# A change to a kernel

A Trainium2 kernel in raw Bass. Each change is traced through the code before it is run; then its result is given, and at the end why.

## The inputs

From the reference program:

~~~python
D_MODEL = 2048
BATCH = 1
SEQ = 256
DEPTH = 1
DEC_BATCH = 8
DEC_SEQ = 1
PAST_LEN = 2048
PAGE_SIZE = 128
D_MIX = D_MODEL
D_HGRN = D_MIX // 2
HGRN_DK = 128
HGRN_DV = 128
HGRN_HEADS = D_HGRN // HGRN_DV
D_FORGET = HGRN_HEADS * HGRN_DK
D_POOL = D_MIX - D_HGRN
POOL_WINDOWS = (2, 4, 8, 16)
N_POOL = len(POOL_WINDOWS)
D_PG = D_POOL // N_POOL
POOL_BUF = max(POOL_WINDOWS) - 1
D_IN = 2 * D_FORGET + 2 * D_HGRN + D_POOL
D_FF = -(-(8 * D_MODEL) // (3 * 256)) * 256
PLE_DIM = 256
CHUNK = 16
EPS = 1e-6
kernel_name = "hymba_hgrn2_multiscale_pool_decoder"
_drawn_inputs = setup_inputs
def setup_inputs(seed: int = 0) -> dict:
    key = jax.random.key(seed)
    ks = jax.random.split(key, 20)
    f32 = jnp.float32
    def nrm(k, shape, scale):
        return jax.random.normal(k, shape, f32) * scale
    def gain(k, shape):
        return 1.0 + 0.02 * jax.random.normal(k, shape, f32)
    return {
        'x_prompt': nrm(ks[0], (BATCH, SEQ, D_MODEL), 1.0),
        'x_sample': nrm(ks[1], (DEC_BATCH, DEC_SEQ, D_MODEL), 1.0),
        'state_hgrn': nrm(ks[2], (DEPTH, DEC_BATCH, HGRN_HEADS, HGRN_DK, HGRN_DV), 0.5),
        'state_pool': nrm(ks[3], (DEPTH, DEC_BATCH, POOL_BUF, D_POOL), 1.0),
        'p_prompt': nrm(ks[4], (DEPTH, BATCH, SEQ, PLE_DIM), 1.0),
        'p_sample': nrm(ks[5], (DEPTH, DEC_BATCH, DEC_SEQ, PLE_DIM), 1.0),
        'g_mix': gain(ks[6], (DEPTH, D_MODEL)),
        'w_in': nrm(ks[7], (DEPTH, D_MODEL, D_IN), D_MODEL ** -0.5),
        'lb_logits': nrm(ks[8], (DEPTH, D_FORGET), 0.5),
        'g_head': gain(ks[9], (DEPTH, HGRN_DV)),
        'w_pool': nrm(ks[10], (DEPTH, N_POOL, D_PG, D_PG), D_PG ** -0.5),
        'pool_scale': gain(ks[11], (DEPTH, D_POOL)),
        'w_out': nrm(ks[12], (DEPTH, D_MIX, D_MODEL), D_MIX ** -0.5),
        'g_ffn': gain(ks[13], (DEPTH, D_MODEL)),
        'w_gate_up': nrm(ks[14], (DEPTH, D_MODEL, 2 * D_FF), D_MODEL ** -0.5),
        'w_down': nrm(ks[15], (DEPTH, D_FF, D_MODEL), D_FF ** -0.5),
        'w_ple': nrm(ks[16], (DEPTH, PLE_DIM, D_MODEL), PLE_DIM ** -0.5),
        'g_ple': gain(ks[17], (DEPTH, D_MODEL)),
        'w_ple_gate': nrm(ks[18], (DEPTH, D_MODEL, D_MODEL), D_MODEL ** -0.5),
        'g_final': gain(ks[19], (D_MODEL,)),
    }
def setup_inputs(seed=0):
    import zlib
    import numpy as np
    out = dict(_drawn_inputs(seed))
    spreads = {}
    factors = {'g_head': 7.106, 'pool_scale': 5.444, 'g_ffn': 4.746, 'g_ple': 7.438, 'g_final': 2.91}
    for name, (base, spread) in spreads.items():
        noise = np.random.default_rng([zlib.crc32(name.encode()), seed]).standard_normal(out[name].shape)
        drawn = base * np.exp(spread * noise) if base else spread * noise
        out[name] = __import__('jax').numpy.asarray(drawn.astype(out[name].dtype))
    for name, factor in factors.items():
        out[name] = (out[name] * factor).astype(out[name].dtype)
    return out
~~~

## The kernel

This version passes the check below. Parts that the changes do not touch are left out, as marked.

~~~python
from contextlib import ExitStack
import numpy as np
import concourse.bass as bass
from concourse import mybir
ALU = mybir.AluOpType
ACT = mybir.ActivationFunctionType
F32 = mybir.dt.float32
F16 = mybir.dt.float16
U8 = mybir.dt.uint8
P = 128
D = 2048
KT = D // P
SEQ = 256
NSAMP = 8
TOK = SEQ + NSAMP
HEADS = 8
DK = 128
PAIRS = HEADS // 2
WINDOWS = (2, 4, 8, 16)
POOL_BUF = max(WINDOWS) - 1
PLE = 256
DFF = 5632
FT = DFF // P
EPS = 1e-6
LEVELS = 8
COLS = 512
BLOCK_KT = 2
TPG = COLS // P
RAW_SLOTS = 4
HL_SLOTS = 8
AHEAD = 4
WSCALE = 1024.0
NSCALE = 8.0
# ... lines 34 to 41 left out
VEC_AT = {}
for _name, _n in VEC_ROWS:
    VEC_AT[_name] = (sum(n for _, n in VEC_ROWS[:len(VEC_AT)]), _n)
NVEC = sum(n for _, n in VEC_ROWS)
class Stage:
    def __init__(self, prev, groups, bpg, closed=False, vstep=None, after_pad=False, dmas=1):
        self.dmas = dmas
        self.groups, self.bpg, self.closed, self.after_pad = groups, bpg, closed, after_pad
# ... lines 50 to 58 left out
        self.t_end = self.t0 + TPG * closings
# ... lines 60 to 84 left out
S_IN = Stage(None, 10, 8)
S_POOL = Stage(S_IN, 1, 2, closed=True)
S_OUT = Stage(S_POOL, 4, 8)
S_PLE = Stage(S_OUT, 1, 4, closed=True)
S_FFN = Stage(S_PLE, DFF // 256, 8, dmas=2)
S_DOWN = Stage(S_FFN, 4, FT // BLOCK_KT, vstep=24)
S_GATE = Stage(S_DOWN, 4, 8, after_pad=True)
# ... lines 92 to 121 left out
def drain_of(name):
    return JOBS[JOB[name]][1], drained_value(JOB[name])
def build(nc, io):
    with ExitStack() as ctx:
        def sb(name, shape, dt=F32):
            return ctx.enter_context(nc.sbuf_tensor(name, shape, dt))
        def sem(name):
            return ctx.enter_context(nc.semaphore(name))
# ... lines 130 to 137 left out
        n_hi = nrm[:, 0:KT * TOK // 2].bitcast(F16).rearrange("p (k t) -> p k t", t=TOK)
        n_lo = nrm[:, KT * TOK // 2:].bitcast(F16).rearrange("p (k t) -> p k t", t=TOK)
        m_hi = mix[:, 0:KT * TOK // 2].bitcast(F16).rearrange("p (k t) -> p k t", t=TOK)
        m_lo = mix[:, KT * TOK // 2:].bitcast(F16).rearrange("p (k t) -> p k t", t=TOK)
        x_tok = xe[:, 0:2 * D].rearrange("p (a d) -> p a d", a=2)
        x_smp = xe[0:NSAMP, 2 * D:3 * D]
        e_all = xe[:, 0:KT * TOK].rearrange("p (k t) -> p k t", t=TOK)
# ... lines 145 to 148 left out
        pd_all = u_all
# ... lines 150 to 152 left out
        xn_tok = big[:, 0:2 * D].rearrange("p (a d) -> p a d", a=2)
        xn_smp = big[0:NSAMP, 2 * D:3 * D]
        ple_tok = big[:, 3 * D:3 * D + 2 * PLE].rearrange("p (a d) -> p a d", a=2)
        ple_smp = big[0:NSAMP, 3 * D + 2 * PLE:3 * D + 3 * PLE]
        vec_rows = big[0:NVEC, 3 * D + 3 * PLE:3 * D + 3 * PLE + P]
        junk = big[:, 4 * D:5 * D]
# ... lines 159 to 162 left out
        pd_hi = nrm[:, 0:HEADS * TOK // 2].bitcast(F16).rearrange("p (k t) -> p k t", t=TOK)
        pd_lo = nrm[:, HEADS * TOK // 2:HEADS * TOK].bitcast(F16).rearrange("p (k t) -> p k t", t=TOK)
# ... lines 165 to 180 left out
        o_tok = sb("o_tok", [P, HEADS, 2, P])
        gate_t = sb("gate_t", [P, TPG, TOK])
        a32 = sb("a32", [P, 2, TOK])
        tg32 = sb("tg32", [P, 2, TOK])
        ident = sb("ident", [P, P])
        ones = sb("ones", [P, P])
# ... lines 187 to 191 left out
        vec = sb("vec", [P, NVEC])
        gm8 = sb("gm8", [P, KT])
        gf8 = sb("gf8", [P, KT])
        gh8 = sb("gh8", [P, 1])
        ps8 = sb("ps8", [P, 8])
        lbt = sb("lbt", [P, 4, 8])
        nomlb = sb("nomlb", [P, 8])
        ss = sb("ss", [P, 3])
        rs = sb("rs", [P, 3])
        rt = sb("rt", [P, HEADS * 2])
        ss_o = sb("ss_o", [P, HEADS, 2])
        rs_o = sb("rs_o", [P, HEADS, 2])
# ... lines 204 to 206 left out
        pt_hi = sb("pt_hi", [P, 2, TOK], F16)
        pt_lo = sb("pt_lo", [P, 2, TOK], F16)
        u_last = o_tok[0:POOL_BUF + NSAMP, 4:8].rearrange("p h a v -> p (h a v)")
        h_sq, h_ssq = a32[:, 0, :], a32[:, 1, :]
        rstd_bc = gate_t[:, TPG - 1, :]
        acc = ctx.enter_context(nc.psum_tensor("acc", [P, TPG, 512], F32))
        wrk = ctx.enter_context(nc.psum_tensor("wrk", [P, JOB_BANKS, 512], F32))
        landed = [sem(f"landed{s}") for s in range(RAW_SLOTS)]
        hi_done, lo_done, used = sem("hi_done"), sem("lo_done"), sem("used")
        acc_done, acc_free = sem("acc_done"), sem("acc_free")
# ... lines 217 to 223 stand in the diff
        const_ready = sem("const_ready")
        sq_ready, mean_ready, rstd_ready, xn_ready = sem("sq_ready"), sem("mean_ready"), sem("rstd_ready"), sem("xn_ready")
        n_hi_ready, n_ready = sem("n_hi_ready"), sem("n_ready")
        lev_ready, zero_ready, kmask_ready = sem("lev_ready"), sem("zero_ready"), sem("kmask_ready")
        sf_ready, sf_out = sem("sf_ready"), sem("sf_out")
        pool_ready, pd_hi_ready, pd_ready = sem("pool_ready"), sem("pd_hi_ready"), sem("pd_ready")
        mix_tmp, mix_hi, mix_ready = sem("mix_tmp"), sem("mix_hi"), sem("mix_ready")
        ut_ready = sem("ut_ready")
        chain = sem("chain")
# ... lines 233 to 239 stand in the diff
            return (a32, tg32)[k % 4 // 2][:, k % 2, :]
        def y_out(eng, k, scaled):
            name = f"yt_{k}"
            eng.wait_ge(job_done, job_value(name))
# ... lines 244 to 247 left out
        def wait_tile(eng, st, i, n, j=0):
            name, value = st.tile_done(i, n, j)
            eng.wait_ge(named[name], value)
        def rows(ap):
            return ap.rearrange("o (k p) n -> p (o k) n", p=P)
        w_in, w_out, w_ple, w_down, w_gate = (rows(io[n]) for n in ("w_in", "w_out", "w_ple", "w_down", "w_ple_gate"))
# ... lines 254 to 257 left out
        def _(sp):
            def load(st, i, j, src, first=False):
                if not first:
                    sp.wait_ge(lo_done, st.block(i, j) - st.raw_before(i, j) + 1)
                s = st.raw_slot(j)
                dst = raw[:, s, :]
                if st.dmas == 2:
                    dst = dst.rearrange("p (k s n) -> p k s n", k=BLOCK_KT, s=2)
                    for half in range(2):
                        sp.dma_start(dst[:, :, half, :], src[:, :, half, :]).then_inc(landed[s], 16)
                    return
                if len(src.shape) == 3:
                    dst = dst.rearrange("p (k n) -> p k n", k=src.shape[1])
                elif len(src.shape) == 4:
                    dst = dst.rearrange("p (g k n) -> p g k n", g=src.shape[1], k=src.shape[2])
# ... lines 273 to 282 stand in the diff
                for j in range(8):
                    load(S_IN, i, j, std(w_in)(i, j))
            for i in range(G_MAIN, S_IN.groups):
                for j in range(8):
# ... lines 287 to 295 stand in the diff
                for j in range(8):
                    load(S_FFN, i, j, gate_up(i, j))
            with sp.Fori(0, S_DOWN.groups) as i:
                for j in range(S_DOWN.bpg):
# ... lines 300 to 318 left out
        def _(pool):
            links = [0]
            def link(ins):
                links[0] += 1
                ins.then_inc(pool_chain, 1)
                pool.wait_ge(pool_chain, links[0])
# ... lines 325 to 330 stand in the diff
            pool.dma_start(io["new_pool_sample"][0, :, 0:POOL_BUF - 1, :], io["state_pool"][0, :, 1:POOL_BUF, :])\
                .then_inc(buf_stored, 16)
            def windows(gs):
                for g in gs:
                    w = WINDOWS[g]
                    u = u_all[:, 2 * g:2 * g + 2, 0:SEQ]
                    src, m, n = u, 1, 0
                    while m < w:
# ... lines 339 to 341 left out
                        src, m, n = dst, 2 * m, n + 1
# ... lines 343 to 348 left out
            for p in range(PAIRS):
                if p == 2:
                    pool.wait_ge(drained["act"], drain_of("ut_1")[1])
                    pool.dma_start(io["new_pool_prompt"][0, 0, :, :], u_last[0:POOL_BUF, :]).then_inc(buf_stored, 16)
                    pool.dma_start(io["new_pool_sample"][0, :, POOL_BUF - 1, :], u_last[POOL_BUF:, :]).then_inc(buf_stored, 16)
# ... lines 354 to 360 stand in the diff
                        k_mask, kv_smp[:, h % 2, :].unsqueeze(1).to_broadcast([4 * NSAMP, NSAMP, P]),
                        delta[:].unsqueeze(2).to_broadcast([4 * NSAMP, NSAMP, P]),
                        ALU.mult).then_inc(kmask_ready, 1)
                    if p >= 2 and h % 2 == 0:
                        pool.wait_ge(job_done, job_value("ut_1"))
# ... lines 366 to 378 left out
            for k in range(KT):
                if k >= 4:
                    pool.wait_ge(n_ready, k - 3)
                nc.gpsimd.tensor_tensor(ntmp(k), h_all[:, k, :], rstd_bc, ALU.mult).then_inc(xn_ready, 1)
            pool.wait_ge(esq_ready, 1)
            n = KT // 2
            while n:
                step = nc.gpsimd.tensor_tensor(e_sq[:, 0:n * TOK], e_sq[:, 0:n * TOK], e_sq[:, n * TOK:2 * n * TOK], ALU.add)
                if n > 1:
                    link(step)
# ... lines 389 to 394 stand in the diff
                act.wait_ge(landed[st.raw_slot(j)], 16 * st.landed(i, j))
                b = st.block(i, j)
                if not (isinstance(b, int) and b < HL_SLOTS):
                    act.wait_ge(used, b - st.hl_before(i, j) + 1)
                nc.scalar.activation(hi[:, st.hl_slot(j), :], raw[:, st.raw_slot(j), :], ACT.Copy,
                                     scale=WSCALE).then_inc(hi_done, 1)
# ... lines 401 to 404 left out
            def group(st, i, evac, nxt=None, between=None):
                for j in range(AHEAD, st.bpg):
                    split(st, i, j)
                    if between and j == AHEAD + 1:
                        between()
                if nxt is None:
                    for j in range(AHEAD):
                        split(st, i + 1, j)
                else:
                    for j in range(min(AHEAD, nxt.bpg)):
                        split(nxt, 0, j)
# ... lines 416 to 453 stand in the diff
            with act.Fori(4, G_MAIN) as i:
                group(S_IN, i, lambda: None)
            for p in range(PAIRS):
                i = G_MAIN + p
# ... lines 458 to 476 left out
                for h in range(2):
                    for a in range(2):
                        nc.scalar.activation(gate_t[:, 2 * h + a, 0:P], o_ps[:, h, a, :], ACT.Square,
                                             accum_out=ss_o[:, 2 * p + h, a:a + 1])
# ... lines 481 to 488 left out
                act.wait_ge(drained["act"], drain_of(f"sf_{p}")[1])
                act.dma_start(io["new_hgrn_prompt"][0, 0, 2 * p:2 * p + 2].rearrange("h d v -> d h v"), s_final[:])\
                    .then_inc(sf_out, 16)
                if p == 1:
                    for n in range(2):
                        wait_job(f"ut_{n}")
# ... lines 495 to 518 stand in the diff
                    .then_inc(mix_hi, 1)
            for k in range(KT // 2, KT):
                x_tile(k)
            with act.Fori(0, S_OUT.groups - 1) as i:
                group(S_OUT, i, lambda: None)
            group(S_OUT, S_OUT.groups - 1, lambda: None, S_PLE)
            act.wait_ge(acc_free, S_PLE.t0)
            for j in range(4):
                split(S_FFN, 0, j)
                for n in range(TPG):
# ... lines 529 to 545 stand in the diff
            group(S_DOWN, S_DOWN.groups - 1, lambda: None, S_GATE)
            group(S_GATE, 0, lambda: gates(S_GATE, 0, range(TPG), C_H))
            with act.Fori(1, S_GATE.groups - 1) as i:
                group(S_GATE, i, lambda: gates(S_GATE, i, range(TPG), C_H))
            last = S_GATE.groups - 1
# ... lines 551 to 557 stand in the diff
                y_out(act, k, lambda out, src, scale: nc.scalar.activation(out, src, ACT.Copy, scale=scale))
        @block.vector
        def _(dve):
            links = [0]
            stt, ts, tt = nc.vector.scalar_tensor_tensor, nc.vector.tensor_scalar, nc.vector.tensor_tensor
            def link(ins):
                if isinstance(ins, str):
                    dve.wait_ge(drained["dve"], drain_of(ins)[1])
                    return
                links[0] += 1
                ins.then_inc(chain, 1)
                dve.wait_ge(chain, links[0])
            def split(st, i, j):
                dve.wait_ge(hi_done, st.block(i, j) + 1)
                stt(lo[:, st.hl_slot(j), :], raw[:, st.raw_slot(j), :], WSCALE, hi[:, st.hl_slot(j), :],
                    ALU.mult, ALU.subtract).then_inc(lo_done, 1)
            def group(st, i, evac, nxt=None, between=None):
                later = [(st, i, j) for j in range(AHEAD, st.bpg)]
                later += [(st, i + 1, j) for j in range(AHEAD)] if nxt is None else \
                    [(nxt, 0, j) for j in range(min(AHEAD, nxt.bpg))]
                for n, s in enumerate(later):
                    split(*s)
                    if between:
                        between(n)
                evac()
            def wait_job(name):
                dve.wait_ge(job_done, job_value(name))
            def newton(r, v, tmp):
                link(stt(tmp, r, -0.5, r, ALU.mult, ALU.mult))
                link(tt(tmp, tmp, v, ALU.mult))
                return stt(r, tmp, 1.5, r, ALU.add, ALU.mult)
            def rstd_row(name, n):
                link(drain(ts(h_sq, bank(name)[:, 0:TOK], 1.0 / D, EPS, ALU.mult, ALU.add), name))
                nc.vector.reciprocal(rstd_bc, h_sq).then_inc(mean_ready, 1)
                dve.wait_ge(rstd_ready, n)
                return newton(rstd_bc, h_sq, tg32[:, 0, :])
            def drain(ins, name):
                ins.then_inc(drained["dve"], 1)
                return name
            def bank(name):
# ... lines 598 to 603 stand in the diff
            def v(name):
                at, n = VEC_AT[name]
                return vec[:, at:at + n]
# ... lines 607 to 625 stand in the diff
            link(tt(lbt[:, 2, :], lbt[:, 1, :], lbt[:, 2, :], ALU.mult))
# ... lines 627 to 638 stand in the diff
                drain(stt(pt_lo[:, k, :], bank(f"pt_{k}")[:, 0:TOK], NSCALE, pt_hi[:, k, :],
                          ALU.mult, ALU.subtract), f"pt_{k}")
            def one(x, i, n=0):
                return x[:, bass.ds(i * TPG + n, 1)]
            def tile_of(x, i, n):
                return one(x, i, n).rearrange("p a t -> p (a t)")
# ... lines 645 to 754 left out
            for p in range(PAIRS):
# ... lines 756 to 764 left out
                    else:
                        evac_copy(u_all, i, 6)
                group(S_IN, i, finish, S_POOL if i == 9 else None, lambda n: pair_step(p, n))
# ... lines 768 to 773 stand in the diff
                if p == 2:
                    wait_job("ut_1")
                    u_s = u_all[:, :, SEQ:TOK]
                    link(tt(sb_sum[:], sb_sum[:], u_s, ALU.add))
                    for g, w in enumerate(WINDOWS):
                        s = slice(2 * g, 2 * g + 2)
                        last = stt(u_all[:, s, SEQ:TOK], sb_sum[:, s, :], 1.0 / w, u_all[:, s, SEQ:TOK],
                                   ALU.mult, ALU.subtract)
                    last.then_inc(pd_ready, 1)
            dve.wait_ge(drained["dve"], drain_of(f"os_{PAIRS - 1}")[1])
            tt(o_sq[:], o_smp[:], o_smp[:], ALU.mult).then_inc(osq_ready, 1)
# ... lines 785 to 796 stand in the diff
                for a in range(2):
                    ts(o_tok[:, h, a, :], o_tok[:, h, a, :], rs_o[:, h, a:a + 1], None, ALU.mult).then_inc(xn_o, 1)
            dve.wait_ge(rstd_ready, 4)
            link(newton(o_sq[:], o_ms[:], sb_sum[:]))
            link(tt(o_smp[:], o_smp[:], o_sq[:], ALU.mult))
# ... lines 802 to 815 stand in the diff
                wait_job(name)
                stt(tmp, bank(name).rearrange("p (h t) -> p h t", h=2), gh8[:, 0:1],
                    sg_all[:, 2 * j:2 * j + 2, 0:SEQ], ALU.mult, ALU.mult).then_inc(mix_tmp, 1)
                dve.wait_ge(mix_tmp, j + 1)
                dve.wait_ge(mix_hi, 8 + j + 1)
                drain(tt(m_lo[:, 2 * j:2 * j + 2, 0:SEQ], tmp, m_hi[:, 2 * j:2 * j + 2, 0:SEQ], ALU.subtract), name)
# ... lines 822 to 824 left out
            def evac_out(i):
                for n in range(TPG):
                    wait_tile(dve, S_OUT, i, n)
                    h = tile_of(h_all, i, n)
                    stt(h, acc[:, n, 0:TOK], C_N, h, ALU.mult, ALU.add).then_inc(acc_free, 1)
                    dve.wait_ge(acc_free, S_OUT.tile(i, n) + 1)
                    tt(h_sq, h, h, ALU.mult).then_inc(out_chain, 1)
                    dve.wait_ge(out_chain, (i * TPG + n) * 2 + 1)
                    tt(h_ssq, h_ssq, h_sq, ALU.add).then_inc(out_chain, 1)
            with dve.Fori(0, S_OUT.groups - 1) as i:
# ... lines 835 to 845 stand in the diff
                for n in range(2):
                    dve.wait_ge(gate_ready, i * 2 + (24 + n + 1))
                    stt(tg32[:, n, :], acc[:, n, 0:TOK], C_FFN, gate_t[:, n, :], ALU.mult, ALU.mult).then_inc(acc_free, 1)
                dve.wait_ge(acc_free, S_FFN.tile(i, 2))
                for n in range(2):
                    wait_tile(dve, S_FFN, i, 2 + n)
# ... lines 852 to 854 left out
                ts(fh, a32[:], 1.0, None, ALU.mult).then_inc(ffn_chain, 1)
                dve.wait_ge(ffn_chain, i + 1)
                tt(ff_lo[:, bass.ds(i * 2, 2), :], a32[:], fh, ALU.subtract).then_inc(ff_ready, 1)
            dve.wait_ge(buf_stored, 16 * 3)
            with dve.Fori(0, S_FFN.groups - 1) as i:
                group(S_FFN, i, lambda: evac_ffn(i))
# ... lines 861 to 871 stand in the diff
                    wait_tile(dve, S_DOWN, i, n)
                    h, nh = tile_of(h_all, i, n), tile_of(n_hi, i, n)
                    stt(h, acc[:, n, 0:TOK], C_FF, h, ALU.mult, ALU.add).then_inc(acc_free, 1)
                    dve.wait_ge(acc_free, S_DOWN.tile(i, n) + 1)
                    ts(nh, h, HSCALE, None, ALU.mult).then_inc(down_chain, 1)
                    dve.wait_ge(down_chain, i * TPG + (n + 1))
                    stt(tile_of(n_lo, i, n), h, HSCALE, nh, ALU.mult, ALU.subtract).then_inc(n_ready, 1)
            with dve.Fori(0, S_DOWN.groups - 1) as i:
                group(S_DOWN, i, lambda: evac_down(i))
            last_down = S_DOWN.groups - 1
            group(S_DOWN, last_down, lambda: evac_down(last_down), S_GATE)
            def evac_gate(i):
# ... lines 884 to 897 stand in the diff
            for j in range(AHEAD, 8):
                split(S_GATE, last_gate, j)
            evac_gate(last_gate)
            dve.wait_ge(gate_chain, KT * 3)
# ... lines 902 to 914 left out
        def _(pe):
            mm = nc.tensor.matmul
            def stream(st, i, x_hi, x_lo, ready=None, layout=None):
                for j in range(st.bpg):
                    pe.wait_ge(lo_done, st.block(i, j) + 1)
                    if ready:
                        ready(j)
                    for n in range(TPG):
                        if j == 0 or st.closed:
                            t = st.tile(i, n, j)
                            if not (isinstance(t, int) and t < TPG):
                                pe.wait_ge(acc_free, t - (TPG - 1))
                        out = acc[:, n, 0:TOK]
                        for kk in range(BLOCK_KT):
                            at, kt = layout(j, n, kk) if layout else (kk * COLS + n * P, BLOCK_KT * j + kk)
                            wh = hi[:, st.hl_slot(j), at:at + P]
                            wl = lo[:, st.hl_slot(j), at:at + P]
                            first = kk == 0 and (j == 0 or st.closed)
                            final = kk == BLOCK_KT - 1 and (j == st.bpg - 1 or st.closed)
                            mm(out, wh, x_hi[:, kt, :], start=first, stop=False)
                            mm(out, wh, x_lo[:, kt, :], start=False, stop=False)
                            last = mm(out, wl, x_hi[:, kt, :], start=False, stop=final)
                        if n == TPG - 1:
                            last.then_inc(used, 1)
                        elif final:
                            last.then_inc(acc_done, 1)
            def job(name):
                n = JOB[name]
                if n >= JOB_BANKS:
                    pe.wait_ge(drained[JOBS[n - JOB_BANKS][1]], drained_value(n - JOB_BANKS))
                return wrk[:, n % JOB_BANKS, :]
            def tokens_to_features(out, src, smp, k):
# ... lines 947 to 963 stand in the diff
            out = job("sb")
            for k in range(8):
                last = mm(out[:, k * NSAMP:(k + 1) * NSAMP], buf_tok[:, k * P:(k + 1) * P], win_sel[:, k // 2, :],
                          start=True, stop=True)
            last.then_inc(job_done, 1)
            def sample_kv(p):
                pe.wait_ge(kv4_ready, 1)
                out = job(f"kv_{p}")[0:4 * NSAMP, 0:256].bitcast(F16)
                for n, src in enumerate((k4, k4, v4, v4)):
                    last = nc.tensor.transpose(out[:, n * P:(n + 1) * P],
                                               src[:, 2 * p + n % 2].rearrange("p a b -> p (a b)"), ident16[:])
                last.then_inc(job_done, 1)
            def prompt_v(p):
                out = job(f"vt_{p}")
                for n in range(4):
                    last = nc.tensor.transpose(out[:, n * P:(n + 1) * P],
# ... lines 980 to 1013 left out
            for p in range(PAIRS):
# ... lines 1015 to 1041 left out
                for h in range(2):
                    mm(out[:, h * P:(h + 1) * P], k_end_tok[:, h, 0, :], v_tok[:, h, 0, :], start=True, stop=False)
                    last = mm(out[:, h * P:(h + 1) * P], k_end_tok[:, h, 1, :], v_tok[:, h, 1, :], start=False, stop=True)
# ... lines 1045 to 1047 left out
                for h in range(2):
                    for b in range(NSAMP):
                        n = h * NSAMP + b
                        last = mm(out[:, n:n + 1], state[:, h, b, :], q_all[:, pair[h], SEQ + b:SEQ + b + 1],
                                  start=True, stop=True)
                last.then_inc(job_done, 1)
                if p == 1:
                    pe.wait_ge(acc_free, 8 * TPG)
                    for n in range(2):
                        out = job(f"ut_{n}")
                        for k in range(4):
# ... lines 1059 to 1092 stand in the diff
            pe.wait_ge(esum_ready, 1)
            mm(out[:, 0:TOK], ones[:], e_sq[:, 0:TOK], start=True, stop=True).then_inc(job_done, 1)
            with pe.Fori(0, S_DOWN.groups) as i:
                stream(S_DOWN, i, ff_hi, ff_lo, ready=lambda j: pe.wait_ge(ff_ready, j + 1))
            with pe.Fori(0, S_GATE.groups) as i:
                stream(S_GATE, i, n_hi, n_lo, ready=lambda j: pe.wait_ge(n_ready, KT + 2 * j + 2))
            out = job("ys")
            pe.wait_ge(gate_chain, KT * 3)
            for n in range(3):
                m = P if n < 2 else NSAMP
                last = mm(out[0:m, n:n + 1], h_ssq[:, n * P:n * P + m], ones[:, 0:1], start=True, stop=True)
# ... lines 1104 to 1136 left out
    arrays, io = {}, {}
# ... lines 1138 to 1140 left out
        io[name] = nc.dram_tensor(f"in_{name}_dram", a.shape, mybir.dt.from_np(a.dtype), kind="ExternalInput").ap()
    for name, shape in _OUTS:
        io[name] = nc.dram_tensor(f"out_{name}_dram", shape, F32, kind="ExternalOutput").ap()
# ... lines 1144 to 1146 left out
~~~

## The check

Each version is built for the chip and then run in the instruction-level simulator with its race detector on. The run must end, and the outputs must be finite and agree with the reference within bounds. A version can fail by a data race, a semaphore race, a deadlock, NaN or inf, wrong values, a read of memory that it has not written, or a refusal by the build. The simulator fills memory that was never written with NaN and refuses most reads of bytes that still belong to an earlier tile.

## Change 1, to the kernel above

~~~diff
--- before.py
+++ after.py
@@ -217,7 +217,8 @@
         gate_ready = sem("gate_ready")
         job_done = sem("job_done")
         drained = {"act": sem("drained_act"), "dve": sem("drained_dve")}
-        x_in, c_in, v_in, p_in, buf_in = sem("x_in"), sem("c_in"), sem("v_in"), sem("p_in"), sem("buf_in")
+        x_in = [sem("x_in0"), sem("x_in1"), sem("x_in_smp")]
+        id_in, c_in, v_in, p_in, buf_in = sem("id_in"), sem("c_in"), sem("v_in"), sem("p_in"), sem("buf_in")
         state_in = [sem("state_in0"), sem("state_in1")]
         state_out = [sem("state_out0"), sem("state_out1")]
         stored, buf_stored = sem("stored"), sem("buf_stored")
@@ -233,7 +234,8 @@
         pool_chain = sem("pool_chain")
         esq_ready, esum_ready = sem("esq_ready"), sem("esum_ready")
         out_chain, ffn_chain, down_chain, gate_chain = (sem(n) for n in ("out_chain", "ffn_chain", "down_chain", "gate_chain"))
-        osq_ready, kv4_ready, xn_bc, rs_final = sem("osq_ready"), sem("kv4_ready"), sem("xn_bc"), sem("rs_final")
+        e_rstd, e_ready, osq_ready, kv4_ready, xn_bc, rs_final = sem("e_rstd"), sem("e_ready"), sem("osq_ready"), sem("kv4_ready"), sem("xn_bc"), sem("rs_final")
+        rs0_ready, xn_act = sem("rs0_ready"), sem("xn_act")
         ff_ready, hg_ready, xn_o = sem("ff_ready"), sem("hg_ready"), sem("xn_o")
         named = {"used": used, "acc_done": acc_done}
         def ntmp(k):
@@ -273,10 +275,12 @@
                 sp.dma_start(dst, src).then_inc(landed[s], 16)
             def std(w):
                 return lambda i, j: w[:, 2 * j:2 * j + 2, bass.ds(i * COLS, COLS)]
+            def out_block(j):
+                return (j + 4) % 8
             def gate_up(i, j):
                 return w_gu[:, 2 * j:2 * j + 2, :, bass.ds(i * 256, 256)]
-            sp.dma_start(x_tok[:, 0, :], io["x_prompt"][0, 0:P, :]).then_inc(x_in, 16)
-            sp.dma_start(x_tok[:, 1, :], io["x_prompt"][0, P:SEQ, :]).then_inc(x_in, 16)
+            sp.dma_start(x_tok[:, 0, :], io["x_prompt"][0, 0:P, :]).then_inc(x_in[0], 16)
+            sp.dma_start(x_tok[:, 1, :], io["x_prompt"][0, P:SEQ, :]).then_inc(x_in[1], 16)
             for j in range(8):
                 load(S_IN, 0, j, std(w_in)(0, j), first=j < RAW_SLOTS)
             with sp.Fori(1, G_MAIN) as i:
@@ -287,9 +291,9 @@
                     load(S_IN, i, j, std(w_in)(G_COLS[i - G_MAIN], j))
             for j in range(2):
                 load(S_POOL, 0, j, w_pool[:, 2 * j:2 * j + 2, :, :])
-            with sp.Fori(0, S_OUT.groups) as i:
+            for i in range(S_OUT.groups):
                 for j in range(8):
-                    load(S_OUT, i, j, std(w_out)(i, j))
+                    load(S_OUT, i, j, std(w_out)(i, out_block(j)))
             for j in range(4):
                 load(S_PLE, 0, j, w_ple[:, :, j * COLS:(j + 1) * COLS])
             with sp.Fori(0, S_FFN.groups) as i:
@@ -325,6 +329,7 @@
             def load_state(h):
                 pool.dma_start(state[:, h % 2, :, :], io["state_hgrn"][0, :, h, :, :].rearrange("b d v -> d b v"))\
                     .then_inc(state_in[h % 2], 16)
+            pool.wait_ge(lo_done, 8)
             load_state(0)
             load_state(1)
             pool.dma_start(buf_tok, io["state_pool"][0].rearrange("b j c -> (b j) c")).then_inc(buf_in, 16)
@@ -354,7 +359,7 @@
                 for h in (2 * p, 2 * p + 1):
                     if h % 2 == 0:
                         pool.wait_ge(drained["dve"], drain_of(f"kv_{p}")[1])
-                        pool.wait_ge(c_in, 16 * 5)
+                        pool.wait_ge(c_in, 16 * 4)
                     if h:
                         pool.wait_ge(job_done, job_value(f"ou_{h - 1}_1"))
                     nc.gpsimd.tensor_tensor(
@@ -389,6 +394,10 @@
                 else:
                     step.then_inc(esum_ready, 1)
                 n //= 2
+            pool.wait_ge(e_rstd, 1)
+            for k in range(KT):
+                last = nc.gpsimd.tensor_tensor(e_all[:, k, :], e_all[:, k, :], rstd_bc, ALU.mult)
+            last.then_inc(e_ready, 1)
         @block.scalar
         def _(act):
             def split(st, i, j):
@@ -416,38 +425,38 @@
                 evac()
             def wait_job(name):
                 act.wait_ge(job_done, job_value(name))
-            act.dma_start(x_smp, io["x_sample"][:, 0, :]).then_inc(x_in, 16)
+            act.dma_start(x_smp, io["x_sample"][:, 0, :]).then_inc(x_in[2], 16)
+            act.dma_start(ident[:], io["c_ident"]).then_inc(id_in, 16)
             for name, n in VEC_ROWS:
                 at = VEC_AT[name][0]
                 src = io[name].rearrange("a (k p) -> (a k) p", p=P) if name != "g_final" else \
                     io[name].rearrange("(k p) -> k p", p=P)
                 act.dma_start(vec_rows[at:at + n, :], src).then_inc(v_in, 16)
-            act.dma_start(ident[:], io["c_ident"]).then_inc(c_in, 16)
             act.dma_start(masks_f, io["c_masks"]).then_inc(c_in, 16)
             act.dma_start(rcnt[:], io["c_rcnt"]).then_inc(c_in, 16)
             act.dma_start(win_sel[:], io["c_win"]).then_inc(c_in, 16)
             act.dma_start(delta[:], io["c_delta"]).then_inc(c_in, 16)
             act.dma_start(ple_tok, io["p_prompt"][0, 0].rearrange("(a p) d -> p a d", p=P)).then_inc(p_in, 16)
             act.dma_start(ple_smp, io["p_sample"][0, :, 0, :]).then_inc(p_in, 16)
-            act.wait_ge(x_in, 48)
             act.wait_ge(const_ready, 1)
-            for a in range(2):
-                if a:
-                    act.wait_ge(sq_ready, a)
-                nc.scalar.activation(junk, x_tok[:, a, :], ACT.Square, accum_out=ss[:, a:a + 1]).then_inc(sq_ready, 1)
-            act.wait_ge(sq_ready, 2)
-            nc.scalar.activation(junk[0:NSAMP, :], x_smp, ACT.Square, accum_out=ss[0:NSAMP, 2:3]).then_inc(sq_ready, 1)
+            for n, a in enumerate((2, 0, 1)):
+                act.wait_ge(x_in[a], 16)
+                if n:
+                    act.wait_ge(sq_ready, n)
+                m, src = (NSAMP, x_smp) if a == 2 else (P, x_tok[:, a, :])
+                nc.scalar.activation(junk[0:m, :], src, ACT.Square, accum_out=ss[0:m, a:a + 1]).then_inc(sq_ready, 1)
             act.wait_ge(mean_ready, 1)
             nc.scalar.activation(rs[:], rs[:], ACT.Sqrt).then_inc(rstd_ready, 1)
-            act.wait_ge(mean_ready, 2)
-            nc.scalar.activation(lbt[:, 1, :], lbt[:, 0, :], ACT.Exp).then_inc(rstd_ready, 1)
-            for j in range(AHEAD):
-                split(S_IN, 0, j)
+            act.wait_ge(rs0_ready, 1)
+            nc.scalar.activation(xn_tok[:, 1, :], x_tok[:, 1, :], ACT.Copy, scale=rs[:, 1:2]).then_inc(xn_act, 1)
             act.wait_ge(const_ready, 2)
             for k in range(KT):
+                if k % 4 == 0:
+                    split(S_IN, 0, k // 4)
                 wait_job(f"n1_{k}")
                 nc.scalar.activation(n_hi[:, k, :], wrk[:, JOB[f"n1_{k}"] % JOB_BANKS, 0:TOK], ACT.Copy,
                                      scale=gm8[:, k:k + 1]).then_inc(n_hi_ready, 1)
+            nc.scalar.activation(lbt[:, 1, :], lbt[:, 0, :], ACT.Exp).then_inc(rstd_ready, 1)
             group(S_IN, 0, lambda: gates(S_IN, 0, range(TPG), C_N))
             with act.Fori(1, 4) as i:
                 group(S_IN, i, lambda: gates(S_IN, i, range(TPG), C_N))
@@ -495,24 +504,24 @@
                         nc.scalar.activation(u_last[:, n * 512:(n + 1) * 512],
                                              wrk[0:POOL_BUF + NSAMP, JOB[f"ut_{n}"] % JOB_BANKS, :], ACT.Copy)\
                             .then_inc(drained["act"], 1)
+            act.wait_ge(mean_ready, 2)
+            nc.scalar.activation(rs_o[:], rs_o[:], ACT.Sqrt).then_inc(rstd_ready, 1)
+            for j in range(2):
+                for b in (2 * j, 2 * j + 1):
+                    split(S_OUT, 0, b)
+                for n in range(TPG):
+                    wait_tile(act, S_POOL, 0, n, j)
+                    k = TPG * j + n
+                    nc.scalar.activation(m_hi[:, 8 + k, :], acc[:, n, 0:TOK], ACT.Copy, scale=ps8[:, k:k + 1])\
+                        .then_inc(mix_hi, 1)
             act.wait_ge(mean_ready, 3)
-            nc.scalar.activation(rs_o[:], rs_o[:], ACT.Sqrt).then_inc(rstd_ready, 1)
-            act.wait_ge(mean_ready, 4)
             nc.scalar.activation(o_sq[:], o_sq[:], ACT.Sqrt).then_inc(rstd_ready, 1)
-            for j in range(AHEAD):
-                split(S_OUT, 0, j)
             def x_tile(k):
                 wait_job(f"xt_{k}")
                 nc.scalar.activation(h_all[:, k, :], wrk[:, JOB[f"xt_{k}"] % JOB_BANKS, 0:TOK], ACT.Copy)\
                     .then_inc(drained["act"], 1)
             for k in range(KT // 2):
                 x_tile(k)
-            for j in range(2):
-                for n in range(TPG):
-                    wait_tile(act, S_POOL, 0, n, j)
-                    k = TPG * j + n
-                    nc.scalar.activation(m_hi[:, 8 + k, :], acc[:, n, 0:TOK], ACT.Copy, scale=ps8[:, k:k + 1])\
-                        .then_inc(mix_hi, 1)
             for j in range(PAIRS):
                 act.wait_ge(mix_tmp, j + 1)
                 nc.scalar.activation(m_hi[:, 2 * j:2 * j + 2, 0:SEQ], (a32, tg32)[j % 2][:, :, 0:SEQ], ACT.Copy)\
@@ -529,17 +538,18 @@
                     wait_tile(act, S_PLE, 0, n, j)
                     nc.scalar.activation(e_all[:, TPG * j + n, :], acc[:, n, 0:TOK], ACT.Copy, scale=C_N)\
                         .then_inc(acc_free, 1)
-            act.wait_ge(mean_ready, 5)
-            nc.scalar.activation(rstd_bc, rstd_bc, ACT.Sqrt).then_inc(rstd_ready, 1)
-            for k in range(KT):
-                act.wait_ge(xn_ready, 3 + k + 1)
-                nc.scalar.activation(n_hi[:, k, :], ntmp(k), ACT.Copy, scale=gf8[:, k:k + 1]).then_inc(n_hi_ready, 1)
+                if j == 0:
+                    act.wait_ge(mean_ready, 4)
+                    nc.scalar.activation(rstd_bc, rstd_bc, ACT.Sqrt).then_inc(rstd_ready, 1)
+                for k in ((), range(0, 4), range(4, 8), range(8, KT))[j]:
+                    act.wait_ge(xn_ready, 2 + k + 1)
+                    nc.scalar.activation(n_hi[:, k, :], ntmp(k), ACT.Copy, scale=gf8[:, k:k + 1]).then_inc(n_hi_ready, 1)
             act.wait_ge(acc_free, S_PLE.t_end)
             nc.scalar.activation(e_sq, xe[:, 0:KT * TOK], ACT.Square).then_inc(esq_ready, 1)
             with act.Fori(0, S_FFN.groups - 1) as i:
                 group(S_FFN, i, lambda: gates(S_FFN, i, range(2), C_FFN))
             group(S_FFN, S_FFN.groups - 1, lambda: gates(S_FFN, S_FFN.groups - 1, range(2), C_FFN), S_DOWN)
-            act.wait_ge(mean_ready, 6)
+            act.wait_ge(mean_ready, 5)
             nc.scalar.activation(rstd_bc, rstd_bc, ACT.Sqrt).then_inc(rstd_ready, 1)
             with act.Fori(0, S_DOWN.groups - 1) as i:
                 group(S_DOWN, i, lambda: None)
@@ -551,7 +561,7 @@
             for j in range(AHEAD, 8):
                 split(S_GATE, last, j)
             gates(S_GATE, last, range(TPG), C_H)
-            act.wait_ge(mean_ready, 7)
+            act.wait_ge(mean_ready, 6)
             nc.scalar.activation(rs[:], rs[:], ACT.Sqrt).then_inc(rstd_ready, 1)
             act.wait_ge(rs_final, 1)
             for k in range(1, KT, 2):
@@ -598,6 +608,16 @@
                 return wrk[:, JOB[name] % JOB_BANKS, :]
             nc.vector.memset(ones[:], 1.0)
             nc.vector.memset(ss[:], 1.0).then_inc(const_ready, 1)
+            dve.wait_ge(sq_ready, 3)
+            link(ts(ss[:], ss[:], 1.0 / D, EPS, ALU.mult, ALU.add))
+            nc.vector.reciprocal(rs[:], ss[:]).then_inc(mean_ready, 1)
+            dve.wait_ge(rstd_ready, 1)
+            newton(rs[:], ss[:], rt[:, 0:3]).then_inc(rs0_ready, 1)
+            dve.wait_ge(rs0_ready, 1)
+            dve.wait_ge(x_in[2], 16)
+            dve.wait_ge(x_in[0], 16)
+            ts(xn_smp, x_smp, rs[0:NSAMP, 2:3], None, ALU.mult).then_inc(xn_ready, 1)
+            ts(xn_tok[:, 0, :], x_tok[:, 0, :], rs[:, 0:1], None, ALU.mult).then_inc(xn_ready, 1)
             wait_job("vec")
             drain(nc.vector.tensor_copy(vec[:], bank("vec")[:, 0:NVEC]), "vec")
             dve.wait_ge(drained["dve"], 1)
@@ -607,19 +627,17 @@
             ts(gf8[:], v("g_ffn"), NSCALE, None, ALU.mult)
             ts(gh8[:], v("g_head"), NSCALE, None, ALU.mult)
             ts(ps8[:], v("pool_scale"), NSCALE * C_N, None, ALU.mult)
-            ts(gm8[:], v("g_mix"), NSCALE, None, ALU.mult).then_inc(const_ready, 1)
-            dve.wait_ge(sq_ready, 3)
-            link(ts(ss[:], ss[:], 1.0 / D, EPS, ALU.mult, ALU.add))
-            nc.vector.reciprocal(rs[:], ss[:]).then_inc(mean_ready, 1)
-            tt(lbt[:, 0, :], v("lb_logits"), v("lb_logits"), ALU.subtract).then_inc(mean_ready, 1)
-            dve.wait_ge(rstd_ready, 1)
-            link(newton(rs[:], ss[:], rt[:, 0:3]))
-            dve.wait_ge(x_in, 48)
-            ts(xn_tok[:, 0, :], x_tok[:, 0, :], rs[:, 0:1], None, ALU.mult).then_inc(xn_ready, 1)
-            ts(xn_tok[:, 1, :], x_tok[:, 1, :], rs[:, 1:2], None, ALU.mult).then_inc(xn_ready, 1)
-            ts(xn_smp, x_smp, rs[0:NSAMP, 2:3], None, ALU.mult).then_inc(xn_ready, 1)
+            link(ts(gm8[:], v("g_mix"), NSCALE, None, ALU.mult))
+            tt(lbt[:, 0, :], v("lb_logits"), v("lb_logits"), ALU.subtract).then_inc(const_ready, 1)
+            dve.wait_ge(const_ready, 2)
+            for k in range(KT):
+                if k % 4 == 0:
+                    split(S_IN, 0, k // 4)
+                dve.wait_ge(n_hi_ready, k + 1)
+                drain(stt(n_lo[:, k, :], bank(f"n1_{k}")[:, 0:TOK], gm8[:, k:k + 1], n_hi[:, k, :],
+                          ALU.mult, ALU.subtract), f"n1_{k}")
             dve.wait_ge(rstd_ready, 2)
-            dve.wait_ge(c_in, 80)
+            dve.wait_ge(c_in, 64)
             nc.vector.tensor_copy(ident16[:], ident[:])
             link(nc.vector.tensor_copy(masks[:], masks_f))
             link(nc.vector.reciprocal(lbt[:, 2, :], lbt[:, 1, :]))
@@ -627,12 +645,6 @@
             link(tt(lbt[:, 0, :], lbt[:, 2, :], lbt[:, 2, :], ALU.subtract))
             link(ts(lbt[:, 3, :], lbt[:, 0, :], -1.0, 1.0, ALU.mult, ALU.add))
             ts(nomlb[:], lbt[:, 3, :], -1.0, None, ALU.mult)
-            for j in range(AHEAD):
-                split(S_IN, 0, j)
-            for k in range(KT):
-                dve.wait_ge(n_hi_ready, k + 1)
-                drain(stt(n_lo[:, k, :], bank(f"n1_{k}")[:, 0:TOK], gm8[:, k:k + 1], n_hi[:, k, :],
-                          ALU.mult, ALU.subtract), f"n1_{k}")
             for k in range(2):
                 wait_job(f"pt_{k}")
                 link(ts(pt_hi[:, k, :], bank(f"pt_{k}")[:, 0:TOK], NSCALE, None, ALU.mult))
@@ -768,6 +780,9 @@
                 take_scores(p, LEVELS - 2)
                 take_scores(p, LEVELS - 1)
                 head_states(2 * p + 1)
+                if p == PAIRS - 1:
+                    dve.wait_ge(pd_hi_ready, 1)
+                    stt(pd_lo, pd_all, NSCALE, pd_hi, ALU.mult, ALU.subtract).then_inc(pd_ready, 1)
                 wait_job(f"os_{p}")
                 drain(nc.vector.tensor_copy(o_smp[:, 2 * p:2 * p + 2, :],
                                             bank(f"os_{p}")[:, 0:16].rearrange("p (h b) -> p h b", h=2)), f"os_{p}")
@@ -785,12 +800,18 @@
             dve.wait_ge(drained["act"], drain_of(f"o_{PAIRS - 1}")[1])
             link(ts(ss_o[:], ss_o[:], 1.0 / P, EPS, ALU.mult, ALU.add))
             nc.vector.reciprocal(rs_o[:], ss_o[:]).then_inc(mean_ready, 1)
+            for j in range(2):
+                for b in (2 * j, 2 * j + 1):
+                    split(S_OUT, 0, b)
+                for n in range(TPG):
+                    k = TPG * j + n
+                    dve.wait_ge(mix_hi, k + 1)
+                    stt(m_lo[:, 8 + k, :], acc[:, n, 0:TOK], ps8[:, k:k + 1], m_hi[:, 8 + k, :],
+                        ALU.mult, ALU.subtract).then_inc(acc_free, 1)
             wait_job("oss")
             link(drain(ts(o_ms[:], bank("oss")[:, 0:64].rearrange("p (h b) -> p h b", b=NSAMP), 1.0 / P, EPS,
                           ALU.mult, ALU.add), "oss"))
             nc.vector.reciprocal(o_sq[:], o_ms[:]).then_inc(mean_ready, 1)
-            dve.wait_ge(pd_hi_ready, 1)
-            stt(pd_lo, pd_all, NSCALE, pd_hi, ALU.mult, ALU.subtract).then_inc(pd_ready, 1)
             dve.wait_ge(rstd_ready, 3)
             link(newton(rs_o[:], ss_o[:], rt[:].rearrange("p (h a) -> p h a", a=2)))
             for h in range(HEADS):
@@ -802,14 +823,6 @@
             link(stt(o_smp[:], o_smp[:], gh8[:, 0:1], sg_all[:, :, SEQ:TOK], ALU.mult, ALU.mult))
             link(nc.vector.tensor_copy(m_hi[:, 0:HEADS, SEQ:TOK], o_smp[:]))
             tt(m_lo[:, 0:HEADS, SEQ:TOK], o_smp[:], m_hi[:, 0:HEADS, SEQ:TOK], ALU.subtract).then_inc(mix_ready, 1)
-            for j in range(AHEAD):
-                split(S_OUT, 0, j)
-            for j in range(2):
-                for n in range(TPG):
-                    k = TPG * j + n
-                    dve.wait_ge(mix_hi, k + 1)
-                    stt(m_lo[:, 8 + k, :], acc[:, n, 0:TOK], ps8[:, k:k + 1], m_hi[:, 8 + k, :],
-                        ALU.mult, ALU.subtract).then_inc(acc_free, 1)
             for j in range(PAIRS):
                 name = f"ot_{j}"
                 tmp = (a32, tg32)[j % 2][:, :, 0:SEQ]
@@ -835,11 +848,11 @@
                 group(S_OUT, i, lambda: evac_out(i))
             last_out = S_OUT.groups - 1
             group(S_OUT, last_out, lambda: evac_out(last_out), S_PLE)
-            for j in range(4):
-                split(S_FFN, 0, j)
             wait_job("hs")
             rstd_row("hs", 5).then_inc(xn_bc, 1)
             for k in range(KT):
+                if k % 4 == 0:
+                    split(S_FFN, 0, k // 4)
                 dve.wait_ge(n_hi_ready, KT + k + 1)
                 stt(n_lo[:, k, :], ntmp(k), gf8[:, k:k + 1], n_hi[:, k, :], ALU.mult, ALU.subtract).then_inc(n_ready, 1)
             def evac_ffn(i):
@@ -861,11 +874,8 @@
             group(S_FFN, S_FFN.groups - 1, lambda: evac_ffn(S_FFN.groups - 1), S_DOWN)
             dve.wait_ge(ff_ready, S_FFN.groups)
             wait_job("es")
-            link(rstd_row("es", 6))
-            gp = VEC_AT["g_ple"][0]
-            for k in range(KT):
-                last = stt(e_all[:, k, :], e_all[:, k, :], vec[:, gp + k:gp + k + 1], rstd_bc, ALU.mult, ALU.mult)
-            link(last)
+            rstd_row("es", 6).then_inc(e_rstd, 1)
+            dve.wait_ge(e_rstd, 1)
             nc.vector.memset(h_ssq, 0.0)
             def evac_down(i):
                 for n in range(TPG):
@@ -884,14 +894,17 @@
                 for n in range(TPG):
                     dve.wait_ge(gate_ready, i * TPG + (68 + n + 1))
                     h = tile_of(h_all, i, n)
-                    tt(tg32[:, 0, :], gate_t[:, n, :], tile_of(e_all, i, n), ALU.mult).then_inc(acc_free, 1)
+                    stt(tg32[:, 0, :], gate_t[:, n, :], one(g_ple, i, n), tile_of(e_all, i, n),
+                        ALU.mult, ALU.mult).then_inc(acc_free, 1)
                     dve.wait_ge(acc_free, S_GATE.tile(i, n) + 1)
                     tt(h, h, tg32[:, 0, :], ALU.add).then_inc(gate_chain, 1)
                     dve.wait_ge(gate_chain, (i * TPG + n) * 3 + 1)
                     tt(h_sq, h, h, ALU.mult).then_inc(gate_chain, 1)
                     dve.wait_ge(gate_chain, (i * TPG + n) * 3 + 2)
                     tt(h_ssq, h_ssq, h_sq, ALU.add).then_inc(gate_chain, 1)
-            group(S_GATE, 0, lambda: evac_gate(0))
+            at, n = VEC_AT["g_ple"]
+            g_ple = vec[:, at:at + n]
+            group(S_GATE, 0, lambda: (dve.wait_ge(e_ready, 1), evac_gate(0)))
             with dve.Fori(1, S_GATE.groups - 1) as i:
                 group(S_GATE, i, lambda: evac_gate(i))
             last_gate = S_GATE.groups - 1
@@ -947,17 +960,21 @@
                 for a in range(2):
                     nc.tensor.transpose(out[:, a * P:(a + 1) * P], src[:, a, k * P:(k + 1) * P], ident[:])
                 return nc.tensor.transpose(out[:, SEQ:TOK], smp[:, k * P:(k + 1) * P], ident[0:NSAMP, 0:NSAMP])
-            pe.wait_ge(c_in, 80)
+            pe.wait_ge(id_in, 16)
             pe.wait_ge(v_in, 16 * len(VEC_ROWS))
             nc.tensor.transpose(job("vec")[:, 0:NVEC], vec_rows, ident[0:NVEC, 0:NVEC]).then_inc(job_done, 1)
-            pe.wait_ge(xn_ready, 3)
-            for k in range(KT):
-                tokens_to_features(job(f"n1_{k}"), xn_tok, xn_smp, k).then_inc(job_done, 1)
-            pe.wait_ge(p_in, 32)
-            for k in range(2):
-                tokens_to_features(job(f"pt_{k}"), ple_tok, ple_smp, k).then_inc(job_done, 1)
-            pe.wait_ge(drained["dve"], drain_of(f"n1_{KT - 1}")[1])
-            stream(S_IN, 0, n_hi, n_lo)
+            pe.wait_ge(xn_ready, 2)
+            pe.wait_ge(xn_act, 1)
+            def first_jobs(j):
+                if j < 4:
+                    for k in range(4 * j, 4 * j + 4):
+                        tokens_to_features(job(f"n1_{k}"), xn_tok, xn_smp, k).then_inc(job_done, 1)
+                if j == 3:
+                    pe.wait_ge(p_in, 32)
+                    for k in range(2):
+                        tokens_to_features(job(f"pt_{k}"), ple_tok, ple_smp, k).then_inc(job_done, 1)
+                pe.wait_ge(drained["dve"], drain_of(f"n1_{2 * j + 1}")[1])
+            stream(S_IN, 0, n_hi, n_lo, ready=first_jobs)
             with pe.Fori(1, G_MAIN) as i:
                 stream(S_IN, i, n_hi, n_lo)
             pe.wait_ge(buf_in, 16)
@@ -1059,34 +1076,41 @@
                             last = nc.tensor.transpose(out[0:POOL_BUF + NSAMP, k * P:(k + 1) * P],
                                                        u_all[:, 4 * n + k, SEQ - POOL_BUF:TOK], ident[:])
                         last.then_inc(job_done, 1)
+            pe.wait_ge(pd_ready, 2)
+            stream(S_POOL, 0, pd_hi, pd_lo,
+                   layout=lambda j, n, kk: ((n // 2 * 2 + kk) * 256 + n % 2 * P, 2 * (2 * j + n // 2) + kk))
             out = job("oss")
             pe.wait_ge(osq_ready, 1)
             mm(out[:, 0:64], ones[:], o_sq[:].rearrange("p h b -> p (h b)"), start=True, stop=True).then_inc(job_done, 1)
             for k in range(KT // 2):
                 tokens_to_features(job(f"xt_{k}"), x_tok, x_smp, k).then_inc(job_done, 1)
-            pe.wait_ge(pd_ready, 2)
-            stream(S_POOL, 0, pd_hi, pd_lo,
-                   layout=lambda j, n, kk: ((n // 2 * 2 + kk) * 256 + n % 2 * P, 2 * (2 * j + n // 2) + kk))
-            for j in range(PAIRS):
-                out = job(f"ot_{j}")
-                pe.wait_ge(xn_o, 4 * (j + 1))
-                for n in range(4):
-                    last = nc.tensor.transpose(out[:, n * P:(n + 1) * P], o_tok[:, 2 * j + n // 2, n % 2, :], ident[:])
-                last.then_inc(job_done, 1)
-            for k in range(KT // 2, KT):
-                tokens_to_features(job(f"xt_{k}"), x_tok, x_smp, k).then_inc(job_done, 1)
-            def mix_wait(j):
+            def out_jobs(j):
                 if j == 0:
+                    pe.wait_ge(acc_free, S_POOL.t_end)
+                if j in (1, 2):
+                    for q in (2 * j - 2, 2 * j - 1):
+                        out = job(f"ot_{q}")
+                        pe.wait_ge(xn_o, 4 * (q + 1))
+                        for n in range(4):
+                            last = nc.tensor.transpose(out[:, n * P:(n + 1) * P], o_tok[:, 2 * q + n // 2, n % 2, :], ident[:])
+                        last.then_inc(job_done, 1)
+                if j in (2, 3):
+                    for k in range(4 * j, 4 * j + 4):
+                        tokens_to_features(job(f"xt_{k}"), x_tok, x_smp, k).then_inc(job_done, 1)
+                if j == 4:
                     pe.wait_ge(drained["dve"], drain_of(f"ot_{PAIRS - 1}")[1])
                     pe.wait_ge(mix_ready, 1)
-                if j >= 4:
-                    pe.wait_ge(acc_free, S_POOL.t_end)
-            with pe.Fori(0, S_OUT.groups) as i:
-                stream(S_OUT, i, m_hi, m_lo, ready=mix_wait)
-            stream(S_PLE, 0, pt_hi, pt_lo, layout=lambda j, n, kk: (kk * COLS + n * P, kk))
-            out = job("hs")
-            pe.wait_ge(out_chain, 2 * KT)
-            mm(out[:, 0:TOK], ones[:], h_ssq, start=True, stop=True).then_inc(job_done, 1)
+            def out_layout(j, n, kk):
+                return kk * COLS + n * P, BLOCK_KT * ((j + 4) % 8) + kk
+            stream(S_OUT, 0, m_hi, m_lo, ready=out_jobs, layout=out_layout)
+            with pe.Fori(1, S_OUT.groups) as i:
+                stream(S_OUT, i, m_hi, m_lo, layout=out_layout)
+            def sum_h(j):
+                if j == 1:
+                    out = job("hs")
+                    pe.wait_ge(out_chain, 2 * KT)
+                    mm(out[:, 0:TOK], ones[:], h_ssq, start=True, stop=True).then_inc(job_done, 1)
+            stream(S_PLE, 0, pt_hi, pt_lo, ready=sum_h, layout=lambda j, n, kk: (kk * COLS + n * P, kk))
             with pe.Fori(0, S_FFN.groups) as i:
                 stream(S_FFN, i, n_hi, n_lo, ready=lambda j: pe.wait_ge(n_ready, 2 * j + 2))
             out = job("es")
~~~

### Trace

1. Hunks in order.
- Semaphores: `x_in` becomes a list of three; `id_in`, `e_rstd`, `e_ready`, `rs0_ready`, `xn_act` are new.
- SP: `x_in[0]`, `x_in[1]`; `out_block(j)=(j+4)%8` for `w_out`; the S_OUT loop is unrolled.
- Pool: waits `lo_done` 8 before `load_state(0)`; `c_in` falls to 64; a new loop scales `e_all` by `rstd_bc`.
- ACT head: squares in order 2,0,1; `xn_tok[:,1,:]` on ACT; S_IN splits inside the n1 loop; Exp after it.
- ACT middle: `rs_o` Sqrt, S_OUT splits and `m_hi` before the `o_sq` Sqrt. S_PLE loop takes over the n_hi work.
- DVE head: statistics before "vec"; splits inside the n1 loop. Middle: `pd_lo` at p=3, `m_lo` before "oss".
- DVE tail: S_FFN splits inside the n_lo loop; `g_ple` applied in `evac_gate`; `e_ready` waited there.
- PE: n1 and pt jobs inside S_IN group 0; S_POOL before "oss"; ot and xt jobs inside S_OUT group 0; "hs" inside S_PLE.

2. Counters. `rstd_ready`: rs 1, Exp 2, rs_o 3, o_sq 4, hs 5, es 6, final 7. `mean_ready`: rs 1, rs_o 2, o_sq 3, hs 4, es 5, final 6. ACT waits 1, 2, 3, 4, 5, 6 in that order, and `lbt[:,0]` is now covered by `const_ready` 2. `xn_ready` has 2 from DVE, then 16 from Pool, and ACT waits `2 + k + 1`. The counts agree.

3. Start. Does DVE read `x_smp` too early? It waits `x_in[2]` and `x_in[0]`. ACT reads `x_tok[:,1,:]` after its own `x_in[1]` wait, and `rs` after `rs0_ready`. PE waits `xn_ready` 2 and `xn_act` 1. The three `junk` writes are chained by `sq_ready`. Closed.

4. Constants. `ident16` is copied by DVE with only `c_in` 64 waited there. The ident DMA reaches DVE through PE: `pe.wait_ge(id_in, 16)`, then the "vec" job increments `job_done`, then DVE's `wait_job("vec")`. PE reads `win_sel` in "sb" without a `c_in` wait of its own. DVE waits `c_in` 64 before it splits block 4, and PE waits `lo_done` 5 at j=4. Both are ordered. `c_in` now has four DMAs, 64, so no wait stands at a partial count.

5. Does S_IN group 0 deadlock? j=0 needs `lo_done` 1: ACT and DVE split block 0 at k=0 before waiting for n1_0. PE issues n1_0..3, waits for n1_1 drained, and multiplies kt 0,1. j=1 needs `lo_done` 2, split at k=4 once n1_3 is done, which was issued. j=2 needs n1_7 and j=3 needs n1_11, both issued a trip earlier. pt jobs follow n1_15 at j=3. j=4 needs block 4, which DVE splits after `wait_job("pt_1")`, already issued. j=7 waits for n1_15 drained and reads kt 14,15. No cycle. Pool's `lo_done` 8 wait is met when that group's splits end; no printed line before it needs Pool.

6. `pd_lo` overlays the first half of `nrm`, that is `n_hi`. Is S_IN finished? The new stt stands after `group(S_IN, i, finish, S_POOL ...)` at p=3. The body of `finish` and the writer of `pd_hi` are partly left out, so the release of `n_hi` rests on unseen lines. PE's S_POOL waits `pd_ready` 2: one from p=2, one from here. "oss" later needs `osq_ready`, which DVE gives after os_3, and PE issued os_3 before S_POOL. No cycle in the printed lines.

7. S_POOL and S_OUT. ACT and DVE both split S_OUT blocks 0,1, treat four tiles, split 2,3, treat four more. DVE's `m_lo` waits `mix_hi` k+1 and frees the bank; PE's j=1 tiles wait `acc_free`. S_OUT trip j=0 loads rows of block 4 and `out_layout` gives kt 8,9: they match. j=3 gives 14,15; j=4 gives 0,1; j=7 gives 6,7. j=0 waits `S_POOL.t_end`, which covers `m_lo` 8..15.

8. Jobs keep their order: oss, xt_0..7, ot_0..3, xt_8..15. At j=1, ot_0 and ot_1 come after ACT's early x_tiles. xt_8..11 need the ot banks drained, which takes `mix_tmp` and `mix_hi` and no stream progress. Block 4 of S_OUT is split by DVE after ot_3 and by ACT after xt_15, both issued by j=3. Closed.

9. S_PLE. "hs" is issued before j=1's matmuls and needs `out_chain` 32 from evac_out(3), which does not wait for it. ACT at j=0 waits `mean_ready` 4 after its four evacuations. DVE split 1 at k=4 needs ACT's split at j=1; split 2 at k=8 needs j=2, before which ACT only needs xn 0..3. Pool's `n_ready` k-3 for k=4..7 needs n_lo 0..3. At the last, DVE's split 3 at k=12 needs ACT's j=3 split, made before n_hi 8. No cycle.

10. The end of e. DVE does `rstd_row("es", 6).then_inc(e_rstd, 1)`. Pool then runs sixteen `tensor_tensor(e_all[:, k, :], e_all[:, k, :], rstd_bc, ALU.mult)`, the last with `e_ready`. DVE waits `e_ready` before `evac_gate(0)`, so `e_all` is ordered. What of the other operand? `rstd_bc = gate_t[:, TPG - 1, :]`, that is `gate_t[:, 3, :]`.

11. Who next writes `gate_t[:, 3, :]`? S_FFN gates use `range(2)` only. ACT's `group(S_GATE, 0, lambda: gates(S_GATE, 0, range(TPG), C_H))` fills tiles 0..3, since `evac_gate` reads `gate_t[:, n, :]` for n up to 3. Before the change DVE itself read `rstd_bc` and did `link(last)` before evac_down; S_GATE's matmuls wait `n_ready`, so ACT's write followed that read.

12. Is there still a path from Pool's last read to ACT's write? `e_ready` is waited only by DVE, in the lambda run after the S_GATE group 0 splits. ACT's gate write depends on S_GATE tiles, which PE computes after `n_ready` from evac_down. evac_down follows only `dve.wait_ge(e_rstd, 1)`, a wait for DVE's own instruction. ACT's splits depend on `landed` and `used`. None descends from `e_ready`. The body of `gates` is left out, but the diff prints every use of the new `e_ready`, and no instruction of Pool after the e_rstd wait increments anything else.

13. Could the lengthy S_DOWN order it? It makes the overlap unlikely in time, but is no semaphore. The Trainium skill's architecture page ("The Big Picture") says engines run in parallel and synchronise only through semaphores. Pool's read and ACT's write of `gate_t[:, 3, :]` are unordered.

14. `one(g_ple, i, n)` is a `[P,1]` slice of `vec`, written long before; the Vector engine takes such an operand. `e_all` times gain times gate keeps the same product.

15. Weighing. Startup, the rotated S_OUT and the S_PLE interleave close on their printed waits. The remaining fault is the moved read of `rstd_bc` on Pool with only DVE waiting for its end while ACT overwrites the same bytes. Values would probably still be right, so a detector that follows semaphore order should report it as a data race; hidden lines in `gates` and step 6 leave some doubt.

Verdict before the run: it fails with a data race (chance of passing: 30 in 100).

### Result

The version failed with a data race.

~~~text
RaceCondition: Single-core race (core 0)
WRITE(gate_t) without proper synchronization with prior op READ(gate_t) which is Pool instruction #105, but this WRITE is only synchronized with Pool instructions through #89.
Prior Instruction I-857 :  PL TensorTensor out=[dt.float32@xe_set+3960:[[6144, 128], [1, 264]]] in=[dt.float32@xe_set+3960:[[6144, 128], [1, 264]], dt.float32@gate_t_set+792:[[1056, 128], [1, 264]]] op=AluOpType.mult  update:S[e_ready]++1
Current Instruction I-1915 : ACT Activation wait:S[used]>=390 out=[dt.float32@gate_t_set+792:[[1056, 128], [1, 264]]] in=[dt.float32@acc_set+1536:[[2048, 128], [1, 264]], 0, 0.00390625, 0] func=ActivationFunctionType.Sigmoid  update:S[gate_ready]++1
~~~

## Trying a fix

Step 12 found it: Pool #105 is the k=15 product (`xe_set+3960`) reading `rstd_bc` at `gate_t_set+792`; ACT's I-1915 overwrites it, ordered only through #89, before all sixteen reads. ACT must wait for `e_ready` before its first S_GATE gates; inside the lambda, splits stay free.

~~~diff
--- before.py
+++ after.py
@@ -555,5 +555,5 @@
                 group(S_DOWN, i, lambda: None)
             group(S_DOWN, S_DOWN.groups - 1, lambda: None, S_GATE)
-            group(S_GATE, 0, lambda: gates(S_GATE, 0, range(TPG), C_H))
+            group(S_GATE, 0, lambda: (act.wait_ge(e_ready, 1), gates(S_GATE, 0, range(TPG), C_H)))
             with act.Fori(1, S_GATE.groups - 1) as i:
                 group(S_GATE, i, lambda: gates(S_GATE, i, range(TPG), C_H))
~~~

The wait puts all sixteen Pool reads before ACT's writes of `gate_t[:, 3, :]`; later groups follow in ACT's order. Pool's loop needs only `e_rstd`, given before S_DOWN is evacuated, so no cycle arises. `e_ready` has one increment and now two waits for 1, so no count moves. The remaining risk is a second fault after this point, in the last gates or the left-out output lines, or values that no run has yet compared. Chance of passing: 86 in 100.

The patched version passed the check.

The run confirms that the added wait closes the reported race and that no second fault shows in the simulator; the patched version was not run on a chip. It cures the fault and keeps the moved products on Pool. It gives up a little overlap: the gates of tiles 0 to 2 in that group also wait, though only tile 3 shares bytes with `rstd_bc`. By the printed code, a wait for `e_ready` on DVE before the first `evac_down` would order the pair as well, through `n_ready` and PE's S_GATE matmuls; that was not run.

## Why change 1 failed

The rule is that of the Trainium skill's architecture overview: engines run in parallel and synchronise only through semaphores. A wait by DVE for Pool's end therefore orders nothing on ACT until something that DVE does afterwards reaches ACT.

Before the change DVE read `rstd_bc` itself and did `link(last)` before `evac_down`, so `n_ready` and PE's S_GATE matmuls carried the end of that read to ACT. On a chip nothing orders the pair either, but all of S_DOWN lies between, so actual damage looks unlikely (not run).

The trace in hindsight. The trace's forecast was right, and by the true cause. Steps 10 to 12 decided it, and they hold.

Step 11 inferred the write of tile 3 without the body of `gates`; the message confirms it. Step 6 rested on the unseen body of `finish` and the unseen writer of `pd_hi`, and step 8 on the unseen value of `JOB_BANKS`. The patched version passes, so in the simulator the startup, S_POOL, S_OUT and S_PLE reorderings and the `pd_lo` overlay hold together; no run tested one of these hunks alone.

To carry over. When a read of a shared scratch alias such as `rstd_bc` moves to another engine, find the next writer of those bytes under every name and check that this write is ordered after the new reader's completion. A wait by the consumer of the result covers the reused input only if the write is itself ordered after that wait.
